# A change to a kernel

A Trainium2 kernel in Tile. Each change is traced through the code before it is run; then its result is given, and at the end why.

## The inputs

From the reference program:

~~~python
D_MODEL = 1024
BATCH = 1
SEQ = 512
DEPTH = 2
GRID_W = 64
CTX_LEN = 256
N_MIXERS = 4
HEAD_DIM = 64
GQA_HEADS = 16
GQA_KV_HEADS = 4
CONV_WIDTH = 31
DIFF_HEADS = 8
DIFF_V_DIM = 2 * HEAD_DIM
SWA_HEADS = 16
SWA_KV_HEADS = 4
WINDOW = 128
Q_BLOCK = 128
D_FF = 4 * D_MODEL
ROPE_THETA = 10000.0
EPS = 1e-6
NEG_INF = -1e30
kernel_name = 'hybrid_interleaved_dit_prefix_trunk'
_drawn_inputs = setup_inputs
def setup_inputs(seed: int = 0) -> dict:
    key = jax.random.key(seed)
    ks = iter(jax.random.split(key, 48))
    D = D_MODEL
    def nrm(shape, scale):
        return jax.random.normal(next(ks), shape, jnp.float32) * scale
    def gain(shape):
        return 1.0 + nrm(shape, 0.02)
    nA, nB, nC, nD = (_n_layers_of(m) for m in range(N_MIXERS))
    gqa_w = (GQA_HEADS + 2 * GQA_KV_HEADS) * HEAD_DIM
    swa_w = (SWA_HEADS + 2 * SWA_KV_HEADS) * HEAD_DIM
    return {
        'x': nrm((BATCH, SEQ, D), 1.0),
        'c': nrm((BATCH, D), 1.0),
        'ctx': nrm((BATCH, CTX_LEN, D), 1.0),
        'c_ctx': nrm((D,), 1.0),
        'norm1_g': gain((DEPTH, D)),
        'norm2_g': gain((DEPTH, D)),
        'mod_w': nrm((DEPTH, D, 6 * D), 0.5 * D ** -0.5),
        'mod_b': nrm((DEPTH, 6 * D), 0.02),
        'mlp_up': nrm((DEPTH, D, D_FF), D ** -0.5),
        'mlp_down': nrm((DEPTH, D_FF, D), D_FF ** -0.5),
        'gqa_w_qkv': nrm((nA, D, gqa_w), D ** -0.5),
        'gqa_q_g': gain((nA, HEAD_DIM)),
        'gqa_k_g': gain((nA, HEAD_DIM)),
        'gqa_w_o': nrm((nA, GQA_HEADS * HEAD_DIM, D), (GQA_HEADS * HEAD_DIM) ** -0.5),
        'conv_w_pw1': nrm((nB, D, 2 * D), D ** -0.5),
        'conv_b_pw1': nrm((nB, 2 * D), 0.02),
        'conv_w_dw': nrm((nB, CONV_WIDTH, D), CONV_WIDTH ** -0.5),
        'conv_b_dw': nrm((nB, D), 0.02),
        'conv_ln_g': gain((nB, D)),
        'conv_ln_b': nrm((nB, D), 0.02),
        'conv_w_pw2': nrm((nB, D, D), D ** -0.5),
        'conv_b_pw2': nrm((nB, D), 0.02),
        'diff_w_qkv': nrm((nC, D, 3 * DIFF_HEADS * DIFF_V_DIM), D ** -0.5),
        'diff_q_g': gain((nC, HEAD_DIM)),
        'diff_k_g': gain((nC, HEAD_DIM)),
        'diff_lam_q1': nrm((nC, HEAD_DIM), 0.1),
        'diff_lam_k1': nrm((nC, HEAD_DIM), 0.1),
        'diff_lam_q2': nrm((nC, HEAD_DIM), 0.1),
        'diff_lam_k2': nrm((nC, HEAD_DIM), 0.1),
        'diff_subln_g': gain((nC, DIFF_V_DIM)),
        'diff_w_o': nrm((nC, DIFF_HEADS * DIFF_V_DIM, D), (DIFF_HEADS * DIFF_V_DIM) ** -0.5),
        'swa_w_qkv': nrm((nD, D, swa_w), D ** -0.5),
        'swa_q_g': gain((nD, HEAD_DIM)),
        'swa_k_g': gain((nD, HEAD_DIM)),
        'swa_sink': nrm((nD, SWA_HEADS), 0.5),
        'swa_w_o': nrm((nD, SWA_HEADS * HEAD_DIM, D), (SWA_HEADS * HEAD_DIM) ** -0.5),
    }
def setup_inputs(seed=0):
    import zlib
    import numpy as np
    out = dict(_drawn_inputs(seed))
    spreads = {}
    factors = {'ctx': 5.129,
     'norm1_g': 8.0,
     'norm2_g': 4.345,
     'gqa_q_g': 8.0,
     'gqa_k_g': 8.0,
     'conv_b_pw1': 64.0,
     'conv_b_dw': 64.0,
     'conv_ln_g': 64.0,
     'conv_ln_b': 64.0,
     'conv_b_pw2': 64.0}
    for name, (base, spread) in spreads.items():
        noise = np.random.default_rng([zlib.crc32(name.encode()), seed]).standard_normal(out[name].shape)
        drawn = base * np.exp(spread * noise) if base else spread * noise
        out[name] = jnp.asarray(drawn.astype(out[name].dtype))
    for name, factor in factors.items():
        out[name] = (out[name] * factor).astype(out[name].dtype)
    return out
~~~

## The kernel

This version passes the check below. Parts that the changes do not touch are left out, as marked.

~~~python
from contextlib import ExitStack
import numpy as np
import concourse.bass as bass
import concourse.tile as tile
from concourse import mybir
from concourse._compat import with_exitstack
F32 = mybir.dt.float32
F32R = mybir.dt.float32r
AF = mybir.ActivationFunctionType
ALU = mybir.AluOpType
AX = mybir.AxisListType
PSUM = bass.MemoryType.PSUM
P = 128
D = 1024
NT = D // P
SEQ = 512
CTX = 256
DFF = 4096
HD = 64
NH = 16
NKV = 4
NKEY = CTX + SEQ
NKT = NKEY // P
TAPS = 31
PAD = TAPS // 2
EPS = 1e-6
NPH = 4
NGRP = D * NPH // P
NBLK = 9
PAR = [("cc", 16), ("modb", 96), ("n1g", 16), ("n2g", 16), ("bpw1", 16), ("bdw", 8), ("lng", 8), ("lnb", 8), ("bpw2", 8)]
POFF = {}
_o = 0
for _n, _w in PAR:
# ... lines 34 to 40 stand in the diff
    COFF[_n] = (_o, _w)
    _o += _w
NCST = _o
@with_exitstack
def trunk(ctx: ExitStack, tc: tile.TileContext, par, cst, crep, xT, cT, modp, modt, wqkv, wo, up, down, pw1, wtoe, pw2, out):
    nc = tc.nc
    pers = ctx.enter_context(tc.tile_pool(name="pers", bufs=1))
    wraw = ctx.enter_context(tc.tile_pool(name="wraw", bufs=2))
    whl = ctx.enter_context(tc.tile_pool(name="whl", bufs=4))
    sm = ctx.enter_context(tc.tile_pool(name="sm", bufs=4))
    tp = ctx.enter_context(tc.tile_pool(name="tp", bufs=1))
    def tmp(n=512, dt=F32):
        return tp.tile([P, n], dt, tag="t", name="t", bufs=6)
    ps = ctx.enter_context(tc.tile_pool(name="ps", bufs=1, space=PSUM))
    rr = [0]
    def mm_bank():
        i = rr[0] % 5
        rr[0] += 1
        if i < 3:
            return ps.tile([P, 512], F32, tag="mm", name="mm", bufs=3)
        return ps.tile([P, 512], F32, tag="pv", name="pv", bufs=2)
    def ms_bank():
        return ps.tile([P, 512], F32, tag="ms", name="ms", bufs=1)
    par_t = pers.tile([P, NPAR], F32, name="par_t")
    nc.sync.dma_start(par_t, par)
# ... lines 66 to 99 stand in the diff
            hi = whl.tile([P, 1024], F32R, tag="whi", name="whi")
            lo = whl.tile([P, 1024], F32R, tag="wlo", name="wlo")
            r = raw[:, i * 1024:(i + 1) * 1024]
            nc.scalar.copy(hi, r)
            nc.vector.tensor_tensor(out=lo, in0=r, in1=hi.bitcast(F32), op=ALU.subtract)
            res.append((hi, lo))
        def at(o, n):
            hi, lo = res[o // 1024]
            o %= 1024
            return hi[:, o:o + n], lo[:, o:o + n]
        return at
    wlist = []
    for c in (2, 0, 1):
        for h in range(2):
            wlist.append(wqkv[c, h])
    for i in range(4):
        wlist.append(wo[i])
# ... lines 117 to 124 left out
        for kind, g in mlp_order():
# ... lines 126 to 135 left out
    def w_fetch():
        if wpos[0] < len(wlist):
            raw = wraw.tile([P, 2048], F32, tag="raw", name="raw")
            nc.sync.dma_start(raw, wlist[wpos[0]])
            wpos[0] += 1
            wready.append(split(raw))
    def w_next(ahead=1):
        while len(wready) < 1 + ahead and wpos[0] < len(wlist):
            w_fetch()
        return wready.pop(0)
    def rsqrt_small(v, n):
        s = sm.tile([P, 8], F32, tag="s1", name="s1")
        nc.scalar.activation(s[:, :n], v, AF.Ln)
        r0 = sm.tile([P, 8], F32, tag="s2", name="s2")
        nc.scalar.activation(r0[:, :n], s[:, :n], AF.Exp, scale=-0.5)
        t = sm.tile([P, 8], F32, tag="s3", name="s3")
        nc.vector.tensor_tensor(out=t[:, :n], in0=r0[:, :n], in1=r0[:, :n], op=ALU.mult)
        nc.vector.scalar_tensor_tensor(out=t[:, :n], in0=t[:, :n], scalar=-0.5, in1=v, op0=ALU.mult, op1=ALU.mult)
# ... lines 154 to 188 stand in the diff
        nc.scalar.activation(hi, t[:, :n], AF.Identity, bias=B)
        nc.vector.scalar_tensor_tensor(out=lo, in0=t[:, :n], scalar=B, in1=hi.bitcast(F32), op0=ALU.add, op1=ALU.subtract)
    def passes(acc, ahi, alo, bhi, blo, first, last):
        nc.tensor.matmul(acc, lhsT=ahi, rhs=bhi, start=first, stop=False)
        nc.tensor.matmul(acc, lhsT=ahi, rhs=blo, start=False, stop=False)
        nc.tensor.matmul(acc, lhsT=alo, rhs=bhi, start=False, stop=last)
    mcol = pers.tile([P, 12, NT], F32, name="mcol")
    gcol = pers.tile([P, 12, NT], F32, name="gcol")
    modi = {}
    def mod_slot(l, v):
        return l * 6 + v
    mod_raw = []
    def mod_fetch():
        if len(mod_raw) + mod_pos[0] < len(mod_units):
            idx, b, i = mod_units[mod_pos[0] + len(mod_raw)]
            raw = wraw.tile([P, 1024], F32, tag="mraw", name="mraw", bufs=2)
            nc.sync.dma_start(raw, modt[idx, b, :, i * 1024:(i + 1) * 1024])
            mod_raw.append(raw)
    def mod_unit(raw, idx, b, i):
        l, v = MODV[idx]
        s = mod_slot(l, v)
        part = sm.tile([P, 4], F32, tag="mp", name="mp")
# ... lines 211 to 216 left out
        if b == 3 and i == 1:
            mb = pcol("modb", l * 48 + v * 8, 8)
            nc.vector.tensor_tensor(out=mcol[:, s], in0=mcol[:, s], in1=mb, op=ALU.add)
            if v in (1, 4):
                g = pcol("n1g" if v == 1 else "n2g", l * 8, 8)
                nc.vector.scalar_tensor_tensor(out=gcol[:, s], in0=mcol[:, s], scalar=1.0, in1=g, op0=ALU.add, op1=ALU.mult)
# ... lines 223 to 225 left out
    def mod_run(k):
        for _ in range(k):
            if mod_pos[0] < len(mod_units):
                while len(mod_raw) < 2 and len(mod_raw) + mod_pos[0] < len(mod_units):
                    mod_fetch()
                u = mod_units[mod_pos[0]]
                mod_pos[0] += 1
                mod_unit(mod_raw.pop(0), *u)
                mod_fetch()
    def col(l, v, j):
# ... lines 236 to 251 stand in the diff
                        for k in range(NT):
# ... lines 253 to 269 stand in the diff
                        for m in range(4):
                            acc = mm_bank()
                            for k in range(4):
                                passes(acc, *w(k * 512 + m * P, P), *at[g * 4 + k], k == 0, k == 3)
                            j = i * 4 + m
# ... lines 275 to 335 stand in the diff
            go = COFF[gname][0]
            for ci, cn in enumerate(("cos", "sin")):
                co = COFF[cn][0]
                for hf in range(2):
                    nc.gpsimd.tensor_tensor(
                        out=t_[:, :, ci, hf * 32:(hf + 1) * 32],
                        in0=cst_t[:, co:co + 128].rearrange("p (t d) -> p t d", t=4),
# ... lines 343 to 361 stand in the diff
            s = tmp()
            nc.scalar.activation(s[:, :nh * HD], acc[:, :nh * HD], AF.Square)
            ss = sm.tile([P, 8], F32, tag="s0", name="s0")
            nc.vector.tensor_reduce(out=ss[:, :nh], in_=s[:, :nh * HD].rearrange("p (h d) -> p h d", d=HD),
                                    op=ALU.add, axis=AX.X)
            nc.vector.tensor_scalar(out=ss[:, :nh], in0=ss[:, :nh], scalar1=1.0 / HD, scalar2=EPS,
                                    op0=ALU.mult, op1=ALU.add)
            return rsqrt_small(ss[:, :nh], nh)
        def rope(acc, nh, tab, dst):
            src = acc[:, :nh * HD].rearrange("p (h d) -> p h d", d=HD)
            m = []
            for ci in range(2):
                t = tmp()
                tv = t[:, :nh * HD].rearrange("p (h d) -> p h d", d=HD)
                nc.vector.tensor_tensor(out=tv, in0=src, in1=tab[:, ci].unsqueeze(1).to_broadcast([P, nh, HD]),
                                        op=ALU.mult)
                m.append(tv)
            nc.vector.tensor_tensor(out=dst[:, :, 0:32], in0=m[0][:, :, 0:32], in1=m[1][:, :, 32:64], op=ALU.subtract)
            nc.vector.tensor_tensor(out=dst[:, :, 32:64], in0=m[1][:, :, 0:32], in1=m[0][:, :, 32:64], op=ALU.add)
        def scale_heads(dst, r, nh):
            nc.gpsimd.tensor_tensor(out=dst, in0=dst, in1=r[:, :nh].unsqueeze(2).to_broadcast([P, nh, HD]), op=ALU.mult)
        def qkv_gemm(acc, hi_of, lo_of, ws):
            for half in range(2):
                for kk in range(4):
                    k = half * 4 + kk
                    w1, w2 = ws[half](kk * 512, 512)
# ... lines 388 to 401 stand in the diff
                                        in1=kg.unsqueeze(1).to_broadcast([P, NKV, HD]), op=ALU.mult)
            else:
                rope(acc, NKV, tk[:, t - 2], knat[t])
            scale_heads(knat[t], r, NKV)
            vv = acc[:, 256:512].rearrange("p (a b d) -> p a b d", a=2, b=2)
            nc.scalar.copy(vt[:, t].rearrange("p (a b d) -> p a b d", a=2, b=3)[:, :, 0::2, :], vv)
        for c in range(2):
            ws = [w_next(), w_next()]
            for tt in range(4):
                acc = mm_bank()
                qkv_gemm(acc, lambda k: hh[k][:, tt * P:(tt + 1) * P], lambda k: hl[k][:, tt * P:(tt + 1) * P], ws)
                r = head_rstd(acc, 8)
                dst = qnat[tt][:, c * 8:(c + 1) * 8]
                rope(acc, 8, tq[:, tt], dst)
                scale_heads(dst, r, 8)
            if c == 0:
                for pr in range(2):
                    tps = ps.tile([P, 2, 512], F32, tag="sn", name="sn", bufs=1)
# ... lines 420 to 424 left out
                    for e in range(2):
                        kv = 2 * pr + e
                        src = tv[e * HD:(e + 1) * HD, :NKEY]
# ... lines 428 to 431 left out
        qs = {}
        nmx = {}
        def q_prep(pr):
# ... lines 435 to 439 left out
            for e in range(2):
                q1 = ap.tile([P, SEQ], F32R, tag="qq", name="q1", bufs=8)
                q2 = ap.tile([P, SEQ], F32R, tag="qq", name="q2", bufs=8)
                src = tps[e * HD:(e + 1) * HD]
# ... lines 444 to 447 left out
        def row_max(h, tt):
            q1, _ = qs[h]
# ... lines 450 to 452 left out
            sn = ps.tile([P, 2, 512], F32, tag="sn", name="sn", bufs=1)
# ... lines 454 to 457 left out
        def max_diag(h):
            nm = nmx.pop(h)
            dg = tmp(512, F32R)
# ... lines 461 to 474 left out
            p_ = ap.tile([P, SEQ], F32, tag="pp", name="pp", bufs=8)
            nc.scalar.activation(p_, s, AF.Exp, scale=1.0 / 8.0)
            return p_
        def weigh(h, t, pv, p_):
            kv = h // 4
            i = (kv // 2 * 3 + kv % 2) * HD
            nc.tensor.matmul(pv, lhsT=vt[:, t, i:i + P], rhs=p_, start=t == 0, stop=t == NKT - 1)
        opair = {}
        def finish(h, pv):
            qs.pop(h)
            e = h % 2
            if e == 0:
                opair[0] = [ap.tile([P, SEQ], F32, tag="pp", name=n, bufs=8) for n in ("dn", "ou")]
            dn, ou = opair[0]
            oo = h // 4 % 2 * HD
            od = HD - oo
            nc.scalar.copy(dn[e * HD:(e + 1) * HD], pv[od:od + HD])
            nc.scalar.copy(ou[e * HD:(e + 1) * HD], pv[oo:oo + HD])
            if e == 1:
                j = h // 2
                rd = ap.tile([P, SEQ], F32, tag="pp", name="rd", bufs=8)
                nc.scalar.activation(rd, dn, AF.Ln)
                nc.scalar.activation(rd, rd, AF.Exp, scale=-1.0)
# ... lines 498 to 504 stand in the diff
        for tt in range(4):
            row_max(0, tt)
        max_row(0, max_diag(0))
        for h in range(NH):
            nxt = h + 1 < NH
            pv = ps.tile([P, 512], F32, tag="pv", name="pv", bufs=2)
            last = None
            dg = None
            for t in range(NKT):
                p_ = scores(h, t)
                if nxt and t < 4:
                    row_max(h + 1, t)
                if nxt and t == 3:
                    dg = max_diag(h + 1)
                if h % 2 == 0 and h + 2 < NH and t == 4:
                    q_prep(h // 2 + 1)
                if last is not None:
                    weigh(h, t - 1, pv, last)
                last = p_
            if nxt:
                max_row(h + 1, dg)
# ... lines 526 to 557 stand in the diff
        nc.sync.dma_start(wt, wtoe)
# ... lines 559 to 564 stand in the diff
            cv = ps.tile([P, 512], F32, tag="pv", name="pv", bufs=2)
            zj = cp.tile([P, SEQ], F32, name=f"z{j}")
            for gq in range(4):
                tz = cp.tile([P, NBLK, P], F32, tag="tz", name="tz", bufs=5)
                nc.vector.tensor_tensor(
                    out=tz.rearrange("p b (s c) -> p (b s) c", s=NPH),
                    in0=i32.unsqueeze(1).to_broadcast([P, NBLK * NPH, 32]),
                    in1=wt[:, j * 4 + gq].unsqueeze(2).to_broadcast([P, NBLK * NPH, 32]), op=ALU.mult)
# ... lines 573 to 593 stand in the diff
            nc.gpsimd.memset(u[:, :, 0:4], 0.0)
            nc.gpsimd.memset(u[:, :, P + 4:], 0.0)
            for gq in range(4):
                ch = slice(gq * 32, (gq + 1) * 32)
                for s in range(NPH):
                    nc.vector.scalar_tensor_tensor(
                        out=u[s * 32:(s + 1) * 32, gq, 4:P + 4], in0=accs[0][ch, s * P:(s + 1) * P],
                        scalar=pcol("bpw1", j)[ch], in1=sg[ch, s * P:(s + 1) * P], op0=ALU.add, op1=ALU.mult)
            us.append(u)
            nc.scalar.activation(x[j], x[j], AF.Identity, bias=gb[:, j:j + 1])
# ... lines 604 to 626 stand in the diff
    def cols(v):
        return np.ascontiguousarray(v.reshape(-1, P).T)
    par = np.zeros((P, NPAR), f)
    def put(name, v):
        o, w = POFF[name]
        par[:, o:o + w] = v
    cc = np.stack([a["c"].reshape(NT, P), a["c_ctx"].reshape(NT, P)], axis=2)
    put("cc", cc.transpose(1, 0, 2).reshape(P, 16))
    put("modb", cols(a["mod_b"]))
    put("n1g", cols(a["norm1_g"]))
    put("n2g", cols(a["norm2_g"]))
    put("bpw1", cols(a["conv_b_pw1"]))
    put("bdw", cols(a["conv_b_dw"]))
    put("lng", cols(a["conv_ln_g"]))
    put("lnb", cols(a["conv_ln_b"]))
    put("bpw2", cols(a["conv_b_pw2"]))
# ... lines 643 to 648 stand in the diff
    inv = (f(1.0) / np.power(f(10000.0), np.arange(0, 32, 2, dtype=f) / f(32))).astype(f)
    ang = np.concatenate([row[:, None] * inv, col[:, None] * inv], axis=-1).astype(f)
    for n, t in (("cos", np.cos(ang)), ("sin", np.sin(ang))):
        o, w = COFF[n]
        cst[:, o:o + w] = t.astype(f).reshape(P, 128)
    for n, k in (("qg", "gqa_q_g"), ("kg", "gqa_k_g")):
        o, w = COFF[n]
        cst[:, o:o + w] = a[k][0][perm][None, :]
    def fm(v):
        return np.ascontiguousarray(v.T.reshape(NT, P, -1).transpose(1, 0, 2))
    def ktile(w, n):
        kt = w.shape[0] // P
        return w.reshape(kt, P, -1, n).transpose(2, 1, 0, 3).reshape(-1, P, kt * n)
    mw = a["mod_w"]
    sh = ktile(mw[0][:, 0:D], 256)
    sc = ktile(mw[0][:, D:2 * D], 256)
    modp = np.ascontiguousarray(np.stack([sc, sh], axis=1).reshape(8, P, 2048))
    mv = [(0, 2), (0, 3), (0, 4), (0, 5)] + [(1, v) for v in range(6)]
# ... lines 667 to 673 left out
    w1 = a["conv_w_pw1"][0].reshape(NT, P, 2, NT, P).transpose(3, 1, 0, 2, 4).reshape(NT, P, 2048)
    cst[:, COFF["i32"][0]:] = np.tile(np.eye(32, dtype=f), (NPH, 1))
# ... lines 676 to 687 left out
        "modp": modp, "modt": modt, "wqkv": wqkv, "wo": ktile(a["gqa_w_o"][0], 256),
# ... lines 689 to 692 left out
def kernel(**inputs):
# ... lines 694 to 698 left out
    for name in _ORDER:
        v = lay[name]
        arrays[f"in_{name}_dram"] = v
        args.append(nc.dram_tensor(f"in_{name}_dram", v.shape, mybir.dt.from_np(v.dtype), kind="ExternalInput").ap())
    args.append(nc.dram_tensor("out_0_dram", (P, NT, SEQ), F32, kind="ExternalOutput").ap())
# ... lines 704 to 708 left out
~~~

## The check

Each version is built for the chip and then run in the instruction-level simulator with its race detector on. The run must end, and the outputs must be finite and agree with the reference within bounds. A version can fail by a data race, a semaphore race, a deadlock, NaN or inf, wrong values, a read of memory that it has not written, or a refusal by the build. The simulator fills memory that was never written with NaN and refuses most reads of bytes that still belong to an earlier tile. Tile gives a tile its slot at its first write; tiles of one tag take their slots in the order in which the code first writes them, while other ready work may be reordered; a deadlock over slots is found when the kernel is built.

## Change 1, to the kernel above

~~~diff
--- before.py
+++ after.py
@@ -34,7 +34,8 @@
     POFF[_n] = (_o, _w)
     _o += _w
 NPAR = _o
-CST = [("ident", P), ("cos", 4 * 32), ("sin", 4 * 32), ("qg", HD), ("kg", HD), ("i32", 32)]
+HS = [slice(0, 256), slice(256, 512)]
+CST = [("ident", P), ("sel", 2), ("cos", 4 * 32), ("sin", 4 * 32), ("qg", HD), ("kg", HD), ("i32", 32)]
 COFF = {}
 _o = 0
 for _n, _w in CST:
@@ -66,34 +67,30 @@
     def pcol(name, i=0, n=1):
         o, _ = POFF[name]
         return par_t[:, o + i:o + i + n]
-    mod_chunks = {}
-    def load_modp(i):
-        t = wraw.tile([P, 2048], F32, tag="raw", name="raw")
-        nc.sync.dma_start(t, modp[i])
-        mod_chunks[i] = t
-    load_modp(0)
     cst_t = pers.tile([P, NCST], F32, name="cst_t")
-    nc.sync.dma_start(cst_t, cst)
     ident = cst_t[:, 0:P]
+    sel = cst_t[0:4, P:P + 2]
     ones = pers.tile([P, P], F32, name="ones")
     nc.vector.memset(ones, 1.0)
     inv_d = pers.tile([P, P], F32, name="inv_d")
     nc.vector.memset(inv_d, 1.0 / D)
     ones_r = pers.tile([P, P], F32R, name="ones_r")
     nc.scalar.copy(ones_r, ones)
-    sil = pers.tile([P, 16], F32, name="sil")
-    nc.scalar.activation(sil, pcol("cc", 0, 16), AF.Silu)
     def act_set(name):
         tc.keep_in_program_order(nc.scalar.preload_act_table_set(name))
+    sil = pers.tile([P, NT, 2], F32, name="sil")
+    sil4 = pers.tile([P, NT * 4 + 96], F32R, name="sil4")
+    nc.vector.memset(sil4[:, NT * 4:].bitcast(F32), 0.0)
+    s4 = sil4[:, 0:NT * 4].rearrange("p (k q) -> p k q", q=4)
+    nc.scalar.activation(sil, pcol("cc", 0, 16).rearrange("p (k q) -> p k q", q=2), AF.Silu)
+    nc.scalar.copy(s4[:, :, 0:2], sil)
+    nc.vector.tensor_tensor(out=s4[:, :, 2:4], in0=sil, in1=s4[:, :, 0:2].bitcast(F32), op=ALU.subtract)
     sbc = pers.tile([P, D], F32, name="sbc")
     nc.sync.dma_start(sbc, crep)
     nc.scalar.activation(sbc, sbc, AF.Silu)
     act_set("natural_log_exp_and_others")
-    hh = [None] * NT
-    hl = [None] * NT
-    def new_h(j):
-        hh[j] = pers.tile([P, SEQ], F32R, tag=f"hh{j}", name=f"hh{j}")
-        hl[j] = pers.tile([P, SEQ], F32R, tag=f"hl{j}", name=f"hl{j}")
+    hh = [pers.tile([P, SEQ], F32R, name=f"hh{j}") for j in range(NT)]
+    hl = [pers.tile([P, SEQ], F32R, name=f"hl{j}") for j in range(NT)]
     def split(raw):
         res = []
         for i in range(2):
@@ -154,35 +151,56 @@
         r = sm.tile([P, 8], F32, tag="s4", name="s4")
         nc.vector.scalar_tensor_tensor(out=r[:, :n], in0=t[:, :n], scalar=1.5, in1=r0[:, :n], op0=ALU.add, op1=ALU.mult)
         return r
-    def bcast_rows(r, nt):
+    def rstd_bcast(sqs, st, rb):
+        nt = sum(q.shape[1] for q in sqs) // P
+        i = 0
+        for q in sqs:
+            for t in range(q.shape[1] // P):
+                nc.tensor.matmul(st[:, i:i + 1], lhsT=q[:, t * P:(t + 1) * P], rhs=inv_d[:, 0:1], start=True, stop=True)
+                i += 1
+        v = sm.tile([P, 8], F32, tag="s0", name="s0")
+        nc.vector.tensor_scalar(out=v[:, :nt], in0=st[:, :nt], scalar1=EPS, scalar2=None, op0=ALU.add)
+        r = rsqrt_small(v[:, :nt], nt)
         dg = tmp()
         nc.vector.tensor_tensor(
             out=dg[:, :nt * P].rearrange("p (t q) -> p t q", t=nt),
             in0=ident.unsqueeze(1).to_broadcast([P, nt, P]),
             in1=r[:, :nt].unsqueeze(2).to_broadcast([P, nt, P]), op=ALU.mult)
-        rb = ms_bank()
-        nc.tensor.matmul(rb[:, :nt * P], lhsT=ones, rhs=dg[:, :nt * P], start=True, stop=True)
-        return rb
-    def rstd_bcast(sqacc, nt):
-        st = ms_bank()
-        for t in range(nt):
-            nc.tensor.matmul(st[:, t:t + 1], lhsT=sqacc[:, t * P:(t + 1) * P], rhs=inv_d[:, 0:1], start=True, stop=True)
-        v = sm.tile([P, 8], F32, tag="s0", name="s0")
-        nc.vector.tensor_scalar(out=v[:, :nt], in0=st[:, :nt], scalar1=EPS, scalar2=None, op0=ALU.add)
-        r = rsqrt_small(v[:, :nt], nt)
-        return bcast_rows(r, nt)
+        nc.tensor.matmul(rb, lhsT=ones, rhs=dg[:, :nt * P], start=True, stop=True)
     class SqAcc:
-        def __init__(self, n):
-            self.n = n
-            self.t = None
-        def add(self, src):
-            s = tmp()
-            nc.scalar.activation(s[:, :self.n], src, AF.Square)
-            if self.t is None:
-                self.t = pers.tile([P, 512], F32, tag="sqa", name="sqa", bufs=2)
-                nc.vector.tensor_copy(self.t[:, :self.n], s[:, :self.n])
+        def __init__(self, eng):
+            self.t = [None, None]
+            self.eng = eng
+        def add(self, src, hf):
+            s = tmp(256)
+            nc.scalar.activation(s, src, AF.Square)
+            if self.t[hf] is None:
+                self.t[hf] = pers.tile([P, 256], F32, tag="sqa", name="sqa", bufs=4)
+                self.eng.tensor_copy(self.t[hf], s)
             else:
-                nc.vector.tensor_tensor(out=self.t[:, :self.n], in0=self.t[:, :self.n], in1=s[:, :self.n], op=ALU.add)
+                self.eng.tensor_tensor(out=self.t[hf], in0=self.t[hf], in1=s, op=ALU.add)
+    def norm_half(sq, hf, A, B):
+        if hf == 0:
+            norm_half.sn = ps.tile([P, 2, 512], F32, tag="sn", name="sn", bufs=1)
+        rb = norm_half.sn[:, hf, 0:256]
+        rstd_bcast([sq.t[hf]], norm_half.sn[:, hf, 256:258], rb)
+        for j in range(NT):
+            modulate(x[j][:, HS[hf]], rb, A(j), B(j), hh[j][:, HS[hf]], hl[j][:, HS[hf]], 256)
+    def pair_gemm(evac, after):
+        ws = [w_next(1), w_next(1)]
+        accs = [mm_bank() for _ in range(4)]
+        for hf in range(2):
+            hs = HS[hf]
+            for k in range(NT):
+                for i in range(4):
+                    passes(accs[i][:, hs], *ws[i // 2](k * 256 + i % 2 * P, P), hh[k][:, hs], hl[k][:, hs],
+                           k == 0, k == NT - 1)
+            if evac is not None:
+                for i in range(4):
+                    evac(i, hf, accs[i][:, hs])
+            if after is not None:
+                after(hf)
+        return accs
     def modulate(src, rb, A, B, hi, lo, n):
         t = tmp()
         nc.vector.scalar_tensor_tensor(out=t[:, :n], in0=src, scalar=A, in1=rb[:, :n], op0=ALU.mult, op1=ALU.mult)
@@ -236,16 +254,28 @@
         return mcol[:, mod_slot(l, v), j:j + 1]
     def acol(l, v, j):
         return gcol[:, mod_slot(l, v), j:j + 1]
-    def mlp(l, sq, final):
-        rb = rstd_bcast(sq.t, 4)
-        for j in range(NT):
-            new_h(j)
-            modulate(x[j], rb, acol(l, 4, j), col(l, 3, j), hh[j], hl[j], SEQ)
-        nsq = None if final else SqAcc(SEQ)
-        with tc.tile_pool(name=f"mlp{l}", bufs=10) as mp:
+    def relu2(mp, at, key, acc):
+        r = tmp()
+        nc.scalar.activation(r, acc, AF.Relu)
+        ah = mp.tile([P, SEQ], F32R, tag="ah", name="ah", bufs=10)
+        al = mp.tile([P, SEQ], F32R, tag="al", name="al", bufs=10)
+        nc.scalar.activation(ah, r, AF.Square)
+        a = tmp()
+        nc.vector.tensor_tensor(out=a, in0=acc, in1=r, op=ALU.mult)
+        nc.vector.tensor_tensor(out=al, in0=a, in1=ah.bitcast(F32), op=ALU.subtract)
+        at[key] = (ah, al)
+    def mlp(l, after):
+        final = after is None
+        sq = SqAcc(nc.vector)
+        with tc.tile_pool(name=f"mlp{l}", bufs=1) as mp:
             at = {}
             for kind, g in mlp_order():
-                if kind == "u":
+                if kind == "u" and g == 0:
+                    accs = pair_gemm(None, None)
+                    for i in range(4):
+                        relu2(mp, at, i, accs[i])
+                    mod_run(4)
+                elif kind == "u":
                     for i in range(2):
                         w = w_next()
                         accs = [mm_bank() for _ in range(2)]
@@ -253,17 +283,9 @@
                             for m in range(2):
                                 passes(accs[m], *w(k * 256 + m * P, P), hh[k], hl[k], k == 0, k == NT - 1)
                         for m in range(2):
-                            r = tmp()
-                            nc.scalar.activation(r, accs[m], AF.Relu)
-                            ah = mp.tile([P, SEQ], F32R, tag="ah", name="ah")
-                            al = mp.tile([P, SEQ], F32R, tag="al", name="al")
-                            nc.scalar.activation(ah, r, AF.Square)
-                            a = tmp()
-                            nc.vector.tensor_tensor(out=a, in0=accs[m], in1=r, op=ALU.mult)
-                            nc.vector.tensor_tensor(out=al, in0=a, in1=ah.bitcast(F32), op=ALU.subtract)
-                            at[g * 4 + i * 2 + m] = (ah, al)
+                            relu2(mp, at, g * 4 + i * 2 + m, accs[m])
                         mod_run(2)
-                else:
+                elif g < 7 or final:
                     for i in range(2):
                         w = w_next()
                         mod_run(1)
@@ -275,61 +297,85 @@
                             nc.vector.scalar_tensor_tensor(out=x[j], in0=acc, scalar=col(l, 5, j), in1=x[j],
                                                            op0=ALU.mult, op1=ALU.add)
                             if g == 7:
-                                if final:
-                                    nc.sync.dma_start(out[:, j], x[j])
-                                else:
-                                    nsq.add(x[j])
-        return nsq
+                                nc.sync.dma_start(out[:, j], x[j])
+                else:
+                    ws = [w_next(1), w_next(1)]
+                    for hf in range(2):
+                        hs = HS[hf]
+                        for j in range(NT):
+                            acc = mm_bank()
+                            for k in range(4):
+                                ah, al = at[g * 4 + k]
+                                passes(acc[:, hs], *ws[j // 4](k * 512 + j % 4 * P, P), ah[:, hs], al[:, hs], k == 0, k == 3)
+                            nc.vector.scalar_tensor_tensor(out=x[j][:, hs], in0=acc[:, hs], scalar=col(l, 5, j),
+                                                           in1=x[j][:, hs], op0=ALU.mult, op1=ALU.add)
+                            sq.add(x[j][:, hs], hf)
+                        after(sq, hf)
     with ExitStack() as st0:
         ap = st0.enter_context(tc.tile_pool(name="ap", bufs=1))
-        ctxt = []
-        sqc = SqAcc(CTX)
-        sqx = SqAcc(SEQ)
-        x0 = []
-        def mod_pair(b):
+        def matvec_chunk(b, v, rows):
+            pair = [ap.tile([P, 1024], F32, tag="q4", name="mraw0", bufs=4) for _ in range(2)]
+            for i in range(2):
+                nc.sync.dma_start(pair[i], modp[b * 2 + v, :, i * 1024:(i + 1) * 1024])
+            return pair
+        def matvec(b, v, pair, pr):
+            for q in range(4):
+                raw = pair[q // 2][:, q % 2 * 512:(q % 2 + 1) * 512]
+                hi = ap.tile([P, 512], F32R, tag="qq", name="mhi", bufs=8)
+                lo = ap.tile([P, 512], F32R, tag="qq", name="mlo", bufs=8)
+                nc.scalar.copy(hi, raw)
+                nc.vector.tensor_tensor(out=lo, in0=raw, in1=hi.bitcast(F32), op=ALU.subtract)
+                for e in range(2):
+                    k = 2 * q + e
+                    for w in (hi, lo):
+                        nc.tensor.matmul(pr, lhsT=sil4[:, 4 * k:4 * k + 96], rhs=w[:, e * 256:(e + 1) * 256],
+                                         start=k == 0 and w is hi, stop=k == NT - 1 and w is lo)
+        ab = pers.tile([P, 2, NT, 2], F32, name="ab")
+        def mod_block(b):
+            pairs = [matvec_chunk(b, v, None) for v in range(2)]
             for v in range(2):
-                i = b * 2 + v
-                if i not in mod_chunks:
-                    load_modp(i)
-                t = mod_chunks[i]
-                pr = ps.tile([P, 512], F32, tag="pv", name="pv", bufs=2)
-                for k in range(NT):
-                    nc.tensor.matmul(pr[0:2, 0:256], lhsT=sil[:, 2 * k:2 * k + 2], rhs=t[:, k * 256:(k + 1) * 256],
-                                     start=k == 0, stop=k == NT - 1)
-                rw = tmp(256)[0:2]
-                nc.scalar.copy(rw, pr[0:2, 0:256])
-                pc = ms_bank()
-                for q in range(2):
-                    nc.tensor.matmul(pc[:, 2 * q:2 * q + 2], lhsT=rw[:, q * P:(q + 1) * P], rhs=ident[0:2, 0:2],
-                                     start=True, stop=True)
+                pr = ms_bank()
+                matvec(b, v, pairs[v], pr[0:96, 0:256])
+                rw = tmp(256)[0:4]
+                nc.scalar.copy(rw, pr[0:4, 0:256])
                 for q in range(2):
                     j = 2 * b + q
-                    bias = pcol("modb", (1 - v) * 8 + j, 1)
+                    pc = col_bank[:, 8 + 4 * j + 2 * v:10 + 4 * j + 2 * v]
+                    nc.tensor.matmul(pc, lhsT=rw[:, q * P:(q + 1) * P], rhs=sel, start=True, stop=True)
                     dst = ab[:, v, j, :]
-                    nc.vector.tensor_scalar(out=dst, in0=pc[:, 2 * q:2 * q + 2], scalar1=bias, scalar2=None, op0=ALU.add)
+                    nc.vector.tensor_scalar(out=dst, in0=pc, scalar1=pcol("modb", (1 - v) * 8 + j, 1), scalar2=None,
+                                            op0=ALU.add)
                     if v == 0:
                         nc.vector.tensor_scalar(out=dst, in0=dst, scalar1=1.0, scalar2=pcol("n1g", j, 1),
                                                 op0=ALU.add, op1=ALU.mult)
-        ab = pers.tile([P, 2, NT, 2], F32, name="ab")
-        mod_pair(0)
+        sn0 = ps.tile([P, 2, 512], F32, tag="sn", name="sn", bufs=1)
+        col_bank = sn0[:, 1]
+        sqc = SqAcc(nc.gpsimd)
+        sqx = SqAcc(nc.gpsimd)
         cx = []
         for i in range(4):
             t = ap.tile([P, 2 * CTX], F32, tag="qq", name="cx", bufs=8)
             nc.sync.dma_start(t, cT[:, i * 2 * CTX:(i + 1) * 2 * CTX])
             for e in range(2):
                 cx.append(t[:, e * CTX:(e + 1) * CTX])
-                sqc.add(cx[-1])
-        mod_pair(1)
+                sqc.add(cx[-1], 0)
+        nc.sync.dma_start(cst_t, cst)
+        mod_block(0)
+        x0 = []
         for j in range(NT):
             t = ap.tile([P, SEQ], F32, tag="kk", name="x0", bufs=8)
             nc.sync.dma_start(t, xT[:, j])
             x0.append(t)
-            sqx.add(t)
-        mod_pair(2)
-        rbc = rstd_bcast(sqc.t, 2)
+            for hf in range(2):
+                sqx.add(t[:, HS[hf]], hf)
         rbc_s = ap.tile([P, CTX], F32, name="rbc_s")
-        nc.scalar.copy(rbc_s, rbc[:, :CTX])
-        mod_pair(3)
+        rbx_s = ap.tile([P, SEQ], F32, tag="vt", name="rbx_s")
+        rbc = mm_bank()
+        rstd_bcast([sqc.t[0]], col_bank[:, 0:2], rbc[:, 0:CTX])
+        nc.scalar.copy(rbc_s, rbc[:, 0:CTX])
+        rbx = mm_bank()
+        rstd_bcast(sqx.t, col_bank[:, 2:6], rbx)
+        nc.scalar.copy(rbx_s, rbx)
         tq = ap.tile([P, 4, 2, HD], F32, name="tq")
         tk = ap.tile([P, 4, 2, HD], F32, name="tk")
         for t_, gname in ((tk, "kg"), (tq, "qg")):
@@ -343,19 +389,35 @@
                         in1=cst_t[:, go + hf * 32:go + (hf + 1) * 32].unsqueeze(1).to_broadcast([P, 4, 32]),
                         op=ALU.mult)
         kg = cst_t[:, COFF["kg"][0]:COFF["kg"][0] + HD]
-        hc = []
-        for j in range(NT):
-            t = ap.tile([P, 2, CTX], F32R, tag="pp", name="hc", bufs=8)
-            modulate(cx[j], rbc_s, ab[:, 0, j, 1:2], ab[:, 1, j, 1:2], t[:, 0], t[:, 1], CTX)
-            hc.append(t)
-        rb = rstd_bcast(sqx.t, 4)
-        for j in range(NT):
-            new_h(j)
-            modulate(x0[j], rb, ab[:, 0, j, 0:1], ab[:, 1, j, 0:1], hh[j], hl[j], SEQ)
-        vt = ap.tile([P, NKT, 6 * HD], F32, name="vt")
+        hc = [None] * NT
+        wkv = [w_next(0), None]
+        kv_acc = []
+        for b in range(4):
+            if b:
+                mod_block(b)
+            if b == 1:
+                wkv[1] = w_next(0)
+            for j in (2 * b, 2 * b + 1):
+                t = ap.tile([P, 2, CTX], F32R, tag="pp", name="hc", bufs=8)
+                modulate(cx[j], rbc_s, ab[:, 0, j, 1:2], ab[:, 1, j, 1:2], t[:, 0], t[:, 1], CTX)
+                hc[j] = t
+                modulate(x0[j], rbx_s, ab[:, 0, j, 0:1], ab[:, 1, j, 0:1], hh[j], hl[j], SEQ)
+            if b == 0:
+                kv_acc = [mm_bank() for _ in range(5)] + [sn0[:, 0]]
+            for t in range(NKT):
+                for j in (2 * b, 2 * b + 1):
+                    w1, w2 = wkv[j // 4](j % 4 * 512, 512)
+                    if t < 2:
+                        a, c = hc[j][:, 0, t * P:(t + 1) * P], hc[j][:, 1, t * P:(t + 1) * P]
+                    else:
+                        a, c = hh[j][:, (t - 2) * P:(t - 1) * P], hl[j][:, (t - 2) * P:(t - 1) * P]
+                    nc.tensor.matmul(kv_acc[t], lhsT=a, rhs=w1, start=j == 0, stop=False)
+                    nc.tensor.matmul(kv_acc[t], lhsT=a, rhs=w2, start=False, stop=False)
+                    nc.tensor.matmul(kv_acc[t], lhsT=c, rhs=w1, start=False, stop=j == NT - 1)
+        vt = ap.tile([P, NKT, 6 * HD], F32, tag="vt", name="vt")
         nc.gpsimd.memset(vt.rearrange("p t (a b d) -> p t a b d", a=2, b=3)[:, :, :, 1, :], 1.0)
         knat = [ap.tile([P, NKV, HD], F32, name=f"knat{t}") for t in range(NKT)]
-        qnat = [ap.tile([P, NH, HD], F32, name=f"qnat{t}") for t in range(4)]
+        qnat = [ap.tile([P, NH * HD], F32, tag="q4", name="qnat", bufs=4).rearrange("p (h d) -> p h d", d=HD) for t in range(4)]
         k1 = [ap.tile([P, NKEY], F32R, tag="kk", name=f"k1_{i}", bufs=8) for i in range(NKV)]
         k2 = [ap.tile([P, NKEY], F32R, tag="kk", name=f"k2_{i}", bufs=8) for i in range(NKV)]
         def head_rstd(acc, nh):
@@ -388,14 +450,8 @@
                     nc.tensor.matmul(acc, lhsT=hi_of(k), rhs=w1, start=k == 0, stop=False)
                     nc.tensor.matmul(acc, lhsT=hi_of(k), rhs=w2, start=False, stop=False)
                     nc.tensor.matmul(acc, lhsT=lo_of(k), rhs=w1, start=False, stop=k == NT - 1)
-        ws = [w_next(), w_next()]
         for t in range(NKT):
-            acc = mm_bank()
-            if t < 2:
-                qkv_gemm(acc, lambda k: hc[k][:, 0, t * P:(t + 1) * P], lambda k: hc[k][:, 1, t * P:(t + 1) * P], ws)
-            else:
-                tt = t - 2
-                qkv_gemm(acc, lambda k: hh[k][:, tt * P:(tt + 1) * P], lambda k: hl[k][:, tt * P:(tt + 1) * P], ws)
+            acc = kv_acc[t]
             r = head_rstd(acc, NKV)
             if t < 2:
                 nc.vector.tensor_tensor(out=knat[t], in0=acc[:, :256].rearrange("p (h d) -> p h d", d=HD),
@@ -498,7 +554,6 @@
                 nc.vector.tensor_tensor(out=dn, in0=dn, in1=rd, op=ALU.mult)
                 nc.vector.scalar_tensor_tensor(out=rd, in0=dn, scalar=-2.0, in1=rd, op0=ALU.add, op1=ALU.mult)
                 nc.vector.scalar_tensor_tensor(out=ou, in0=ou, scalar=-1.0, in1=rd, op0=ALU.mult, op1=ALU.mult)
-                new_h(j)
                 nc.scalar.copy(hh[j], ou)
                 nc.vector.tensor_tensor(out=hl[j], in0=ou, in1=hh[j].bitcast(F32), op=ALU.subtract)
         q_prep(0)
@@ -526,32 +581,30 @@
             weigh(h, NKT - 1, pv, last)
             finish(h, pv)
             mod_run(2)
-    def proj_residual(l, v, sq):
-        for i in range(4):
-            w = w_next()
-            accs = [mm_bank() for _ in range(2)]
-            for k in range(NT):
-                for m in range(2):
-                    passes(accs[m], *w(k * 256 + m * P, P), hh[k], hl[k], k == 0, k == NT - 1)
-            for m in range(2):
-                j = 2 * i + m
-                nc.vector.scalar_tensor_tensor(out=x[j], in0=accs[m], scalar=col(l, v, j), in1=x[j],
+    def proj_residual(l, v, after):
+        sq = SqAcc(nc.vector)
+        for half in range(2):
+            def evac(i, hf, acc):
+                j = half * 4 + i
+                hs = HS[hf]
+                nc.vector.scalar_tensor_tensor(out=x[j][:, hs], in0=acc, scalar=col(l, v, j), in1=x[j][:, hs],
                                                op0=ALU.mult, op1=ALU.add)
-                sq.add(x[j])
+                sq.add(x[j][:, hs], hf)
+            pair_gemm(evac, (lambda hf: after(sq, hf)) if half else None)
+    def norm_mlp(l):
+        return lambda sq, hf: norm_half(sq, hf, lambda j: acol(l, 4, j), lambda j: col(l, 3, j))
+    def norm_conv(sq, hf):
+        norm_half(sq, hf, lambda j: acol(1, 1, j), lambda j: col(1, 0, j))
     xp = ctx.enter_context(tc.tile_pool(name="xp", bufs=1))
     x = [xp.tile([P, SEQ], F32, name=f"x{j}") for j in range(NT)]
     for j in range(NT):
         nc.sync.dma_start(x[j], xT[:, j])
-    sq = SqAcc(SEQ)
-    proj_residual(0, 2, sq)
-    sq = mlp(0, sq, False)
+    proj_residual(0, 2, norm_mlp(0))
+    mlp(0, norm_conv)
     mod_run(80)
     with ExitStack() as st1:
         cp = st1.enter_context(tc.tile_pool(name="cp", bufs=1))
-        rb = rstd_bcast(sq.t, 4)
-        for j in range(NT):
-            new_h(j)
-            modulate(x[j], rb, acol(1, 1, j), col(1, 0, j), hh[j], hl[j], SEQ)
+        act_set("sigmoid_and_others")
         gb = sm.tile([P, 8], F32, tag="gb", name="gb", bufs=1)
         nc.vector.tensor_tensor(out=gb, in0=mcol[:, mod_slot(1, 2)], in1=pcol("bpw2", 0, 8), op=ALU.mult)
         wt = cp.tile([P, NGRP, NBLK * NPH], F32, name="wt")
@@ -559,6 +612,11 @@
         z = []
         us = []
         zsum = cp.tile([P, SEQ], F32, name="zsum")
+        cb = cp.tile([P, SEQ], F32, name="cb")
+        qs = cp.tile([P, SEQ], F32, name="qs")
+        ds_ = cp.tile([P, SEQ], F32, name="ds_")
+        inv_h = cp.tile([P, P], F32, name="inv_h")
+        nc.gpsimd.memset(inv_h, 2.0 / D)
         i32 = cst_t[:, COFF["i32"][0]:COFF["i32"][0] + 32]
         def conv(j):
             u = us[j]
@@ -573,21 +631,48 @@
                 for b in range(NBLK):
                     nc.tensor.matmul(cv[:, gq * P:(gq + 1) * P], lhsT=tz[:, b], rhs=u[:, gq, b:b + P],
                                      start=b == 0, stop=b == NBLK - 1)
-                for s in range(NPH):
+            for s in range(NPH):
+                for gq in range(4):
                     nc.scalar.activation(zj[gq * 32:(gq + 1) * 32, s * P:(s + 1) * P],
                                          cv[s * 32:(s + 1) * 32, gq * P:(gq + 1) * P], AF.Identity,
                                          bias=pcol("bdw", j)[gq * 32:(gq + 1) * 32])
+            z.append(zj)
+            if j < 4:
+                if j == 0:
+                    nc.gpsimd.tensor_copy(zsum, zj)
+                else:
+                    nc.gpsimd.tensor_tensor(out=zsum, in0=zsum, in1=zj, op=ALU.add)
+                if j == 3:
+                    m = ms_bank()
+                    nc.tensor.matmul(m, lhsT=inv_h, rhs=zsum, start=True, stop=True)
+                    nc.scalar.copy(cb, m)
+                    for i in range(4):
+                        center(i)
+            else:
+                center(j)
+        def center(j):
+            for hf in range(2):
+                hs = HS[hf]
+                nc.vector.tensor_tensor(out=z[j][:, hs], in0=z[j][:, hs], in1=cb[:, hs], op=ALU.subtract)
+                s = tmp(256)
+                nc.scalar.activation(s, z[j][:, hs], AF.Square)
+                if j == 0:
+                    nc.vector.tensor_copy(qs[:, hs], s)
+                    nc.vector.tensor_copy(ds_[:, hs], z[j][:, hs])
+                else:
+                    nc.vector.tensor_tensor(out=qs[:, hs], in0=qs[:, hs], in1=s, op=ALU.add)
+                    nc.vector.tensor_tensor(out=ds_[:, hs], in0=ds_[:, hs], in1=z[j][:, hs], op=ALU.add)
+        for j in range(NT):
             if j == 0:
-                nc.vector.tensor_copy(zsum, zj)
+                accs4 = pair_gemm(None, None)
+            if j < 2:
+                accs = accs4[2 * j:2 * j + 2]
             else:
-                nc.vector.tensor_tensor(out=zsum, in0=zsum, in1=zj, op=ALU.add)
-            z.append(zj)
-        for j in range(NT):
-            w = w_next()
-            accs = [mm_bank() for _ in range(2)]
-            for k in range(NT):
-                for m in range(2):
-                    passes(accs[m], *w(k * 256 + m * P, P), hh[k], hl[k], k == 0, k == NT - 1)
+                w = w_next()
+                accs = [mm_bank() for _ in range(2)]
+                for k in range(NT):
+                    for m in range(2):
+                        passes(accs[m], *w(k * 256 + m * P, P), hh[k], hl[k], k == 0, k == NT - 1)
             sg = tmp()
             nc.scalar.activation(sg, accs[1], AF.Sigmoid, bias=pcol("bpw1", 8 + j))
             u = cp.tile([P, 4, P + 8], F32, tag="u", name="u", bufs=3)
@@ -604,23 +689,41 @@
             if j:
                 conv(j - 1)
         conv(NT - 1)
-        mean = ms_bank()
-        nc.tensor.matmul(mean, lhsT=inv_d, rhs=zsum, start=True, stop=True)
-        sq = SqAcc(SEQ)
-        for j in range(NT):
-            nc.vector.tensor_tensor(out=z[j], in0=z[j], in1=mean, op=ALU.subtract)
-            sq.add(z[j])
-        rb = rstd_bcast(sq.t, 4)
-        for j in range(NT):
-            new_h(j)
-            nc.vector.tensor_tensor(out=z[j], in0=z[j], in1=rb, op=ALU.mult)
-            nc.scalar.activation(hh[j], z[j], AF.Silu, bias=pcol("lnb", j), scale=pcol("lng", j))
-            v = tmp()
-            nc.scalar.activation(v, z[j], AF.Silu, bias=pcol("lnb", j), scale=pcol("lng", j))
-            nc.vector.tensor_tensor(out=hl[j], in0=v, in1=hh[j].bitcast(F32), op=ALU.subtract)
-        sq = SqAcc(SEQ)
-        proj_residual(1, 2, sq)
-    mlp(1, sq, True)
+        act_set("natural_log_exp_and_others")
+        mv = ps.tile([P, 2, 512], F32, tag="sn", name="sn", bufs=1)
+        md, eq = mv[:, 0], mv[:, 1]
+        rs = [None, None]
+        for hf in range(2):
+            hs = HS[hf]
+            nc.tensor.matmul(md[:, hs], lhsT=inv_d, rhs=ds_[:, hs], start=True, stop=True)
+            nc.tensor.matmul(eq[:, hs], lhsT=inv_d, rhs=qs[:, hs], start=True, stop=True)
+            m2 = tmp(256)
+            nc.scalar.activation(m2, md[:, hs], AF.Square)
+            var = cp.tile([P, 256], F32, name=f"var{hf}")
+            nc.vector.scalar_tensor_tensor(out=var, in0=eq[:, hs], scalar=EPS, in1=m2, op0=ALU.add, op1=ALU.subtract)
+            r0 = cp.tile([P, 256], F32, name=f"r0_{hf}")
+            nc.scalar.activation(r0, var, AF.Ln)
+            nc.scalar.activation(r0, r0, AF.Exp, scale=-0.5)
+            rs[hf] = (var, r0)
+        act_set("silu_and_others")
+        for hf in range(2):
+            hs = HS[hf]
+            var, r0 = rs[hf]
+            t = tmp(256)
+            nc.vector.tensor_tensor(out=t, in0=r0, in1=r0, op=ALU.mult)
+            nc.vector.tensor_tensor(out=t, in0=t, in1=var, op=ALU.mult)
+            nc.vector.scalar_tensor_tensor(out=r0, in0=t, scalar=-3.0, in1=r0, op0=ALU.add, op1=ALU.mult)
+            for j in range(NT):
+                n = z[j][:, hs]
+                nc.vector.tensor_tensor(out=n, in0=n, in1=md[:, hs], op=ALU.subtract)
+                nc.vector.scalar_tensor_tensor(out=n, in0=n, scalar=-0.5, in1=r0, op0=ALU.mult, op1=ALU.mult)
+                nc.scalar.activation(hh[j][:, hs], n, AF.Silu, bias=pcol("lnb", j), scale=pcol("lng", j))
+                v = tmp(256)
+                nc.scalar.activation(v, n, AF.Silu, bias=pcol("lnb", j), scale=pcol("lng", j))
+                nc.vector.tensor_tensor(out=hl[j][:, hs], in0=v, in1=hh[j][:, hs].bitcast(F32), op=ALU.subtract)
+        act_set("natural_log_exp_and_others")
+        proj_residual(1, 2, norm_mlp(1))
+    mlp(1, None)
 def _layout(inp):
     f = np.float32
     a = {k: np.asarray(v) for k, v in inp.items()}
@@ -643,6 +746,7 @@
     perm = np.concatenate([np.arange(0, HD, 2), np.arange(1, HD, 2)])
     cst = np.zeros((P, NCST), f)
     cst[:, :P] = np.eye(P, dtype=f)
+    cst[:4, P:P + 2] = np.tile(np.eye(2, dtype=f), (2, 1))
     rows = SEQ // 64
     row = np.repeat(np.arange(rows, dtype=f), 64)
     col = np.tile(np.arange(64, dtype=f), rows)
~~~

### Trace

1. Hunks in order.
- `CST` gains `sel` (2 columns); `HS` halves.
- `cst_t` load moves later; new `sil4` (F32R, 128 columns) with a memset; `hh`/`hl` allocated once.
- `rstd_bcast` takes caller banks; `SqAcc` per half (`sqa`, bufs 4); `norm_half` (`sn`); `pair_gemm` (4 `mm_bank`).
- `relu2`; `mlp` uses `pair_gemm` for g=0 and a halved last down group.
- Prologue: `matvec_chunk` (`q4`, bufs 4), `matvec` (`qq`, bufs 8), `mod_block`, `sn0`, `rbx_s` (tag `vt`).
- K/V GEMM interleaved with `mod_block`, six accumulators; `qnat` on `q4`.
- `new_h` removed; `proj_residual` uses `pair_gemm`.
- Conv: `cb`, `qs`, `ds_`, `center`; new LayerNorm on `sn`.
- Layout: `sel` fill.

2. `sil4` as an F32R operand. `nc.vector.memset(sil4[:, NT * 4:].bitcast(F32), 0.0)` writes columns 32..127 typed F32. Columns 0..31 are written through the F32R view `s4`. `lhsT=sil4[:, 4 * k:4 * k + 96]` reads 0..95 at k=0 and 28..123 at k=7, all written and inside 128. Does the build accept an F32R matmul operand whose bytes were written as F32? In the passing code `ones_r` is made by `nc.scalar.copy(ones_r, ones)` rather than a memset. The Trainium skill ("DMA: Bandwidth & Descriptors") treats a float32r destination as a cast. Whether an F32-typed writer is refused, the Trainium skill does not say. This stays a possible refusal, unproven.

3. Matvec values. Output rows 0..3 are hi(c), hi(ctx), lo(c), lo(ctx) of chunk k. Rows 4..95 are unused: `rw` copies `pr[0:4, 0:256]`. `sel` rows are [1,0],[0,1],[1,0],[0,1], so `pc` column 0 is hi+lo for c and column 1 for ctx. `raw` for q holds k=2q, 2q+1 at 256 columns each, matching `ktile(…, 256)`. `cst_t` is loaded by `nc.sync.dma_start(cst_t, cst)` ahead of `mod_block(0)`, the first reader of `sel`. The memset zeros only feed rows past 3.

4. Tag `qq`, bufs 8. The four `cx` tiles hold 4 slots until `modulate(cx[j], …)` of block b=0..3. `matvec` writes hi, lo per q; each pair is released by its own four matmuls. Four free slots rotate. The matmuls need `pr` (`ms`, bufs 1), released by the previous `nc.scalar.copy(rw, …)`, which is earlier in code. No cycle.

5. Tag `q4`, bufs 4. `mod_block(b)` loads exactly 4 tiles; all are read by `matvec` of the same block, so block b+1 waits only on earlier code. `qnat` is first written after block 3. Tag `vt` (bufs 1): `rbx_s` is last read by `modulate(x0[7], …)`, before the `vt` memset. Both close.

6. PSUM in the prologue. Banks: mm 3, pv 2, ms 1, sn 2 = 8. `rbc`, `rbx` take `rr` 0, 1 (mm) and are released by the copies to `rbc_s`, `rbx_s`. `kv_acc` takes `rr` 2..6: mm, pv, pv, mm, mm, plus `sn0[:, 0]`. That is 3 mm and 2 pv live, within bufs. `col_bank = sn0[:, 1]` is the second bank. `pc` spans columns 8..9 (j=0, v=0) to 38..39 (j=7, v=1), clear of 0..5. Those `start=True` matmuls clear bits in bank 1 only; the Trainium skill ("PSUM — Partial Sum Buffer") gives the zero region as the one bank holding the output. The open group `kv_acc[5]` in bank 0 keeps its bits.

7. K/V indices. `start=j == 0` falls in b=0, `stop=j == NT - 1` in b=3. `wkv[j // 4]`: b=1 has j=2,3 on `wkv[0]`, b=2 has j=4,5 on `wkv[1]`, fetched at b=1. `whl` holds 4 per tag, two per chunk; both chunks fit, with `ahead=0`.

8. `w_next(1)` twice. The first leaves one chunk ready, the second pops it and fetches a third. The third `split` needs whi slots 5 and 6, so on ScalarE it waits until whi tiles are released by the hf=1 matmuls. In `pair_gemm` those follow `evac` and `after(0)` in code, yet read only `hh`, `hl`, weights and the acc bank. The bank's hf=1 write waits on VectorE `evac` of hf=0, which precedes no blocked instruction it needs, given that other work may be reordered. `sq.add` uses tag `t`, not needed by those matmuls. The base `[w_next(), w_next()]` has the same lookahead, but the closing fact is that release depends only on the matmuls. The final down group is the tighter case: hf=1 matmuls need `mm_bank` slots freed by VectorE updates, none needing chunk 3.

9. `norm_half` inside `pair_gemm`. `after(0)` writes `hh[j][:, HS[0]]` while hf=1 reads `hh[k][:, HS[1]]`: disjoint columns. It fires only for `half` 1, after half 0 has read all of `hh`. `start=k == 0` at hf=1 clears the bank's bits, but the hf=0 group is finished and data stays, so `accs[i]` read whole in `relu2` is right. `sn`: statistics in columns 256..257, broadcast in 0..255 of bank hf; each group is a single matmul. `sq.t[hf]` has all eight j by then. `sqa` live: 3 in the prologue, 2 afterwards.

10. `relu2` slots. `ah` keeps bufs 10. `mlp_order()` is left out; its lookahead cannot be counted here.

11. Conv. `accs4[2*j:2*j+2]` gives i=0,1 from `ws[0]` and 2,3 from `ws[1]`, matching per-j `pw1` chunks. Could pv slots cycle? At j=1 `accs4` is fully read before `conv(0)` takes `cv`. At later j the two `accs` are read by the Sigmoid and `u` writes before `conv(j - 1)`, so `cv` waits on earlier code. `cb` is the mean of 512 channels (`2.0 / D`), written at j=3 before `center`. `qs` here shadows nothing live.

12. LayerNorm. d = z − cb, `md` = mean d, var = E[d²] + EPS − md². With channel spread near 64·0.02 plus the conv output, md² is small against E[d²], so `Ln` gets a positive input. Newton: (t − 3)·r0·(−0.5) = r0(1.5 − 0.5·var·r0²), correct. `md` and `eq` sit in separate banks; `mv` is released before `norm_mlp(1)` takes `sn`.

13. Space. Removed `qnat` tiles (16 KiB) now share `q4` (16 KiB); `rbx_s` shares `vt`; `sqa` is 4 KiB either way. `cp` grows by 3×2 KiB + 0.5 KiB + 4×1 KiB; the total cannot be formed with lines left out. `act_set` names are strings resolved at build; their table is not among the printed lines.

14. Weighing. No race, slot cycle or value fault follows from the printed lines. The open items are build-side: the F32-typed write into F32R `sil4` (step 2), then SBUF growth in `cp`. Neither is shown to fail. The riskiest new access is the `lhsT` read of `sil4` up to column 123, whose bytes are covered by the memset line. The forecast is a pass, with a build refusal as the main alternative.

Verdict before the run: it passes the check (chance of passing: 52 in 100).

### Result

The version passed the check.

## Why change 1 passed

A near version read memory that it had not written, or went out of bounds:

~~~text
RuntimeError: Attempt to read data for sbuf tensor hh0_3439 (id: 798) accessed memory that's potentially conflicting with
  - hh0_1658 (line 95, id: 405)
~~~

From that version to this one:

~~~diff
--- before.py
+++ after.py
@@ -90,9 +90,6 @@
     nc.scalar.activation(sbc, sbc, AF.Silu)
     act_set("natural_log_exp_and_others")
-    hh = [None] * NT
-    hl = [None] * NT
-    def new_h(j):
-        hh[j] = pers.tile([P, SEQ], F32R, tag=f"hh{j}", name=f"hh{j}")
-        hl[j] = pers.tile([P, SEQ], F32R, tag=f"hl{j}", name=f"hl{j}")
+    hh = [pers.tile([P, SEQ], F32R, name=f"hh{j}") for j in range(NT)]
+    hl = [pers.tile([P, SEQ], F32R, name=f"hl{j}") for j in range(NT)]
     def split(raw):
         res = []
@@ -185,6 +182,4 @@
     def norm_half(sq, hf, A, B):
         if hf == 0:
-            for j in range(NT):
-                new_h(j)
             norm_half.sn = ps.tile([P, 2, 512], F32, tag="sn", name="sn", bufs=1)
         rb = norm_half.sn[:, hf, 0:256]
@@ -407,5 +402,4 @@
                 modulate(cx[j], rbc_s, ab[:, 0, j, 1:2], ab[:, 1, j, 1:2], t[:, 0], t[:, 1], CTX)
                 hc[j] = t
-                new_h(j)
                 modulate(x0[j], rbx_s, ab[:, 0, j, 0:1], ab[:, 1, j, 0:1], hh[j], hl[j], SEQ)
             if b == 0:
@@ -561,5 +555,4 @@
                 nc.vector.scalar_tensor_tensor(out=rd, in0=dn, scalar=-2.0, in1=rd, op0=ALU.add, op1=ALU.mult)
                 nc.vector.scalar_tensor_tensor(out=ou, in0=ou, scalar=-1.0, in1=rd, op0=ALU.mult, op1=ALU.mult)
-                new_h(j)
                 nc.scalar.copy(hh[j], ou)
                 nc.vector.tensor_tensor(out=hl[j], in0=ou, in1=hh[j].bitcast(F32), op=ALU.subtract)
@@ -714,6 +707,4 @@
             rs[hf] = (var, r0)
         act_set("silu_and_others")
-        for j in range(NT):
-            new_h(j)
         for hf in range(2):
             hs = HS[hf]
~~~

The tightest place is `after(0)` inside `pair_gemm`: `norm_half` writes `hh[j][:, HS[0]]` while the hf=1 `passes` of the same call have still to read `hh[k][:, HS[1]]`. The line `hh = [pers.tile([P, SEQ], F32R, name=f"hh{j}") for j in range(NT)]` keeps both halves in one tile for the whole kernel: columns 0..255 get the new value, columns 256..511 keep the old input.

The near version called `new_h(j)` at `hf == 0` in `norm_half`. `pair_gemm` looks up `hh[k]` afresh each half, so its hf=1 matmuls read columns 256..511 of the new tile before `after(1)` wrote them. With `pers` at bufs=1 and the tag `hh{j}`, those bytes still belonged to the earlier tile. The message matches: `hh0_3439` conflicts with `hh0_1658`. It names no reading instruction, so the k=0, hf=1 matmul of the first `proj_residual` is likely, not shown.

The deciding rule is the check's, seen in the message: most reads through a new tile of bytes that still belong to an earlier tile are refused. `new_h` also stands in the starting kernel, where every call was followed by a write of all `SEQ` columns before any read. What the near version would compute on the chip is not run.

The trace in hindsight. The forecast was right. Step 9 decided it: disjoint columns, firing only for `half` 1. It did not name the single allocation of `hh`/`hl` as what makes the old columns readable; step 14 ranked `sil4` as the riskiest access instead.

Step 4's "released by its own four matmuls" holds, since `matvec` reads each hi/lo pair in four matmuls, two for each tile.

The pass settles, for build and simulator only, the F32-typed memset into `sil4`, the growth of `cp` and the `act_set` names. Steps 10 and 13 rested on left-out lines; step 8 leaned on reordering; step 12's small md² was an estimate.

To carry over. When a norm that overwrites its GEMM's input tiles moves between the two column halves of that GEMM, check whether the list entry is rebound to a new tile before the second half reads it. Disjoint columns suffice only while the tile stays the same one.
